# A change to a kernel

A Trainium2 kernel in raw Bass. Each change is traced through the code before it is run; then its result is given, and at the end why.

## The inputs

From the reference program:

~~~python
D_MODEL = 1024
BATCH = 1
SEQ = 256
DEPTH = 2
HEAD_DIM = 64
CONV_CH = 256
CONV_K = 31
SC_CH = 256
SC_K = 3
SWA_Q_HEADS = 4
SWA_KV_HEADS = 2
WINDOW = 128
BLOCK = 128
FOX_HEADS = 4
N_BUCKETS = 32
MAX_DISTANCE = 128
D_FF = 2816
N_BRANCH = 4
EPS = 1e-6
NEG_INF = -1e30
SWA_COLS = (SWA_Q_HEADS + 2 * SWA_KV_HEADS) * HEAD_DIM
FOX_COLS = 3 * FOX_HEADS * HEAD_DIM + FOX_HEADS
_SIZES = (CONV_CH, CONV_CH,
          SC_CH, SC_CH, SC_CH,
          SWA_Q_HEADS * HEAD_DIM, SWA_KV_HEADS * HEAD_DIM, SWA_KV_HEADS * HEAD_DIM,
          FOX_HEADS * HEAD_DIM, FOX_HEADS * HEAD_DIM, FOX_HEADS * HEAD_DIM, FOX_HEADS,
          N_BRANCH * D_MODEL)
SPLITS = tuple(int(s) for s in np.cumsum(_SIZES)[:-1])
IN_COLS = int(sum(_SIZES))
DEPTH_2 = 4
N_MIXERS = 3
MEM_LEN = 256
DA_HEADS = 8
DA_QK_DIM = 64
DA_V_DIM = 2 * DA_QK_DIM
Q_BLOCK = 128
REL_BUCKETS = 32
REL_MAX_DIST = 128
HG_EXPAND = 128
HG_HEADS = D_MODEL // HG_EXPAND
HG_V_DIM = D_MODEL // HG_HEADS
def setup_inputs(seed=0):
    out = dict(first_inputs(seed))
    for name, value in second_inputs(seed + 1).items():
        if name != "x":
            out[name + "_2"] = value
    return out
def setup_inputs(seed=0):
    import zlib
    import numpy as np
    out = dict(_drawn_inputs(seed))
    spreads = {}
    factors = {'conf_ln_b': 3.394,
     'swa_q_norm': 5.982,
     'swa_k_norm': 6.171,
     'swa_sink': 3.17,
     'fox_q_norm': 4.54,
     'fox_k_norm': 4.076,
     'norm_cross_2': 8.0,
     'norm_ffn_2': 3.164,
     'norm_mem_2': 8.0,
     'norm_final_2': 2.804,
     'da_lk1_2': 4.837,
     'da_lk2_2': 8.0,
     'da_subln_2': 4.53,
     'hg_lower_bounds_2': 6.729,
     'hg_onorm_2': 7.809,
     'sg_vnorm_2': 8.0}
    for name, (base, spread) in spreads.items():
        noise = np.random.default_rng([zlib.crc32(name.encode()), seed]).standard_normal(out[name].shape)
        drawn = base * np.exp(spread * noise) if base else spread * noise
        out[name] = __import__('jax').numpy.asarray(drawn.astype(out[name].dtype))
    for name, factor in factors.items():
        out[name] = (out[name] * factor).astype(out[name].dtype)
    return out
~~~

## The kernel

This version passes the check below. Parts that the changes do not touch are left out, as marked.

~~~python
import math
import numpy as np
import concourse.bass as bass
from concourse import mybir
F32 = mybir.dt.float32
F32R = mybir.dt.float32r
I32 = mybir.dt.int32
ALU = mybir.AluOpType
ACT = mybir.ActivationFunctionType
AX = mybir.AxisListType
P = 128
T = 256
TB = T // P
D = 1024
KD = D // P
DFF = 2816
FP = DFF // 256
UW = 2048
RING = 4
LEAD = RING - 1
L1, L2 = 2, 4
HD = 64
CK, SK = 31, 3
NB = 32
PERIOD = 384
# ... lines 26 to 32 left out
UNITS = L1 * (2 * 3 * FP + 34) + sum({"diff": 16, "hgrn": 20, "sgu": 12}[m] + 16 + 3 * FP for m in MIXERS)
# ... lines 34 to 51 left out
PCOL, NPAR = param_columns()
CCOL = {"ident": (0, P), "causal": (P, T), "reset64": (P + T, T), "reset128": (P + 2 * T, T),
# ... lines 54 to 80 left out
    for n, last in enumerate((128, 256)):
# ... lines 82 to 84 left out
def build(nc, w_units, params_d, consts_d, hot_d, rel_d, x_d, mem_d, ws_d, bs_d, out_d,
          table_d, units=UNITS, stop_after=None):
# ... lines 87 to 93 left out
    raw = sb("raw", RING * UW)
    wh = sb("wh", RING * UW, F32R)
# ... lines 96 to 98 left out
    ah = sb("ah", KD * T, F32R)
    al = sb("al", KD * T, F32R)
    full = sb("full", KD * T)
    mh = sb("mh", KD * T, F32R)
    ml = sb("ml", KD * T, F32R)
    par = sb("par", NPAR)
    con = sb("con", NCONST)
    ones = sb("ones", T)
# ... lines 107 to 116 left out
    def w(name, first, width, dt=F32):
        assert first + width <= WORK
        return sb(name, width, dt, offset=work_at + 4 * first)
# ... lines 120 to 123 left out
    sp = w("sp", 1088, 2 * (SK - 1 + T))
# ... lines 125 to 128 left out
    cum = w("cum", 10824, 3 * T)
    sq1 = w("sq1", 11592, 512)
# ... lines 131 to 136 stand in the diff
    bias2 = w("bias2", 6144, 2048)
    prob2 = w("prob2", 8192, 2048)
# ... lines 139 to 142 left out
    hv = w("hv", 6144, 2048)
    hg = w("hg", 8192, 2048)
# ... lines 145 to 155 stand in the diff
    memx = w("memx", 8192, 2048)
    def chunks(t, n=KD):
        return t[:, 0:n * T].rearrange("p (c t) -> p c t", c=n)
    def pcol(name, c=0, width=1, rows=P):
        first, size = PCOL[name]
        assert c + width <= size
        return par[0:rows, first + c:first + c + width]
    def ccol(name):
        first, size = CCOL[name]
        return con[:, first:first + size]
    ident = ccol("ident")
    G = [nc.alloc_psum_tensor(f"G{i}", [P, 512], F32) for i in range(4)]
    S = [nc.alloc_psum_tensor(f"S{i}", [P, 1024], F32) for i in range(2)]
    sem = {}
    def semaphore(name):
        sem[name] = nc.alloc_semaphore(name)
        return sem[name]
    raw_landed = [semaphore(f"raw_landed{i}") for i in range(RING)]
# ... lines 174 to 180 stand in the diff
    ones_ready = semaphore("ones_ready")
    squares_ready = semaphore("squares_ready")
    sums_ready = semaphore("sums_ready")
    input_squared = semaphore("input_squared")
    added = semaphore("added")
# ... lines 186 to 191 left out
    acts_ready = semaphore("acts_ready")
# ... lines 193 to 196 left out
    x_ready = semaphore("x_ready")
# ... lines 198 to 211 left out
    pe_to_vec = semaphore("pe_to_vec")
    cum_copied = semaphore("cum_copied")
    vec_step = semaphore("vec_step")
    act_step = semaphore("act_step")
    table_out = semaphore("table_out")
    bias_in = semaphore("bias_in")
# ... lines 218 to 224 stand in the diff
        def __init__(self):
            self.taken, self.given, self.last = {}, {}, None
        def next(self, s, k=1):
            self.taken[s.name] = self.taken.get(s.name, 0) + k
            return self.taken[s.name]
        def one(self, s):
            self.given[s.name] = self.given.get(s.name, 0) + 1
            self.last = s
            return 1
        def sofar(self, s):
            return self.given[s.name]
        def latest(self):
            return self.last, self.given[self.last.name]
# ... lines 238 to 240 left out
    for i, kind in enumerate(MIXERS):
# ... lines 242 to 246 left out
    def segments(count, peel):
        loops = (count - peel) // RING
        return count - loops * RING, loops
# ... lines 250 to 254 left out
        return [dict(nk=T, turn=range(4), frees=exp_ready) for g in range(2)]
# ... lines 256 to 274 stand in the diff
                    sp.dma_start(raw[:, j * UW:(j + 1) * UW], w_units[i * RING + j, :, :])\
                        .then_inc(raw_landed[j], 16)
            for c2 in range(KD // 2):
                sp.wait_ge(result, c2 + 1)
# ... lines 279 to 285 stand in the diff
                pool.wait_ge(high_ready, n + 1)
                pool.tensor_tensor(wl[:, j * UW:(j + 1) * UW], raw[:, j * UW:(j + 1) * UW],
                                   wh[:, j * UW:(j + 1) * UW].bitcast(F32), ALU.subtract)\
# ... lines 289 to 293 left out
        def _(pe):
            c = Seen()
            unit = [0]
            gbank, sbank = [0], [0]
# ... lines 298 to 319 left out
            def features(out, j, xh, xl, fcs=2, col=256):
                for fc in range(fcs):
                    for k in range(KD):
                        parts = [(wcut(wh, j, k * 256 + fc * P, P), wcut(wl, j, k * 256 + fc * P, P),
# ... lines 324 to 340 stand in the diff
                    if k % 2 == 0:
                        pe.wait_ge(acts, c.next(acts))
                    for tb in range(TB):
# ... lines 344 to 348 left out
            def tokens(out, j, xh, xl, first=0, width=256, base=0):
                for tb in range(TB):
                    parts = [(xh[:, k * T + tb * P:k * T + tb * P + P], xl[:, k * T + tb * P:k * T + tb * P + P],
                              wcut(wh, j, k * 256 + first, width), wcut(wl, j, k * 256 + first, width))
# ... lines 353 to 366 stand in the diff
                        ins = tokens_by_input(out, j, xh, xl, first)
                    else:
                        ins = tokens(out, j, xh, xl)
                    ins.then_inc(unit_done, 1)
                    unit[0] += 1
# ... lines 372 to 379 left out
            def keep_warm(n):
                k = gbank[0]
                if k - len(G) in gfree:
                    pe.wait_ge(*gfree[k - len(G)])
                for _ in range(n):
                    pe.matmul(G[k % len(G)][:, 0:P], ones[:, 0:P], ones[:, 0:P], start=True, stop=True)
# ... lines 386 to 395 stand in the diff
                pe.wait_ge(squares_ready, c.next(squares_ready))
# ... lines 397 to 400 left out
            def ffn():
                n0 = unit[0]
                s0, v0 = expect.get("silu_ready", 0), expect.get("gated", 0)
                g0 = gbank[0]
                def unit_of(j, u, n, free):
# ... lines 406 to 412 left out
                    ins.then_inc(unit_done, 1)
                head, loops = segments(2 * FP, 4)
# ... lines 415 to 452 left out
                head, loops = segments(FP - 2, 1)
# ... lines 454 to 506 left out
            def head_norm(src, warm):
                out = s_bank(mean_used)
                for k in range(KD):
                    if k % 4 == 0:
                        pe.wait_ge(squares_ready, c.next(squares_ready))
                    ins = pe.matmul(out[0:KD, 0:T], pick[:, KD - 1 - k:2 * KD - 1 - k],
                                    src[:, k * T:(k + 1) * T], start=k == 0, stop=k == KD - 1)
                ins.then_inc(sums_ready, 1)
                keep_warm(warm)
                pe.wait_ge(vec_to_pe, c.next(vec_to_pe))
                for half in range(2):
                    out = s_bank(copied)
                    for k in range(4):
                        hot = ident[0:KD, 4 * half + k:4 * half + k + 1].to_broadcast([KD, P])
                        ins = pe.matmul(out[:, k * T:(k + 1) * T], hot, root[0:KD, 0:T], start=True, stop=True)
                    ins.then_inc(pe_to_vec, 1)
                keep_warm(WARM["head_norm"])
# ... lines 524 to 531 left out
            def mix1(l):
# ... lines 533 to 574 left out
                def score(g, out):
                    kind, qb = ("swa", g) if g < 2 else ("fox", g - 2)
# ... lines 577 to 593 left out
                def values(g, pt):
                    kind, qb = ("swa", g) if g < 2 else ("fox", g - 2)
# ... lines 596 to 631 left out
            def diff(i):
# ... lines 633 to 641 left out
                pe.matmul(out[:, 0:2], ones[0:HD, 0:P], small[0:HD, 16:18], start=True, stop=True)\
                    .then_inc(pe_to_vec, 1)
# ... lines 644 to 660 left out
                def between(g):
                    if g % 2 == 0 and g < 6:
                        projection(2, copied, ah, al)
# ... lines 664 to 670 stand in the diff
                projection(2, copied, ah, al)
                projection(4, act_out, ah, al)
                projection(4, copied, ah, al, kind="tokens")
# ... lines 674 to 680 left out
                ins.then_inc(pe_to_vec, 1)
                keep_warm(WARM["gating"])
                for _ in LEVELS:
                    pe.wait_ge(vec_to_pe, c.next(vec_to_pe))
                    for half in range(2):
# ... lines 686 to 690 left out
                        ins.then_inc(pe_to_vec, 1)
                    keep_warm(WARM["level"])
                pe.wait_ge(vec_to_pe, c.next(vec_to_pe))
                for half in range(2):
                    out = s_bank(copied)
                    for hh in range(4):
                        h = 4 * half + hh
                        for tb in range(2):
                            o = out[:, (2 * hh + tb) * P:(2 * hh + tb + 1) * P]
                            ins = pe.matmul(o, hv[:, tb * D + h * P:tb * D + (h + 1) * P],
                                            logf[:, (2 * h + tb) * P:(2 * h + tb + 1) * P],
                                            start=True, stop=tb == 0)
                            if tb == 1:
                                ins = pe.matmul(o, hv[:, h * P:(h + 1) * P], root[:, h * P:(h + 1) * P],
# ... lines 705 to 711 stand in the diff
                projection(2, act_out, ah, al, kind="tokens")
                projection(4, act_out, ah, al)
                keep_warm(WARM["gating"])
                pe.wait_ge(vec_to_pe, c.next(vec_to_pe))
                for n in range(2):
                    out = s_bank(copied)
                    for g in range(8):
                        ins = pe.matmul(out[:, g * P:(g + 1) * P], sv[:, n * D + g * P:n * D + (g + 1) * P],
# ... lines 720 to 726 stand in the diff
                projection(2, copied, mh, ml)
                projection(4, copied, mh, ml, kind="tokens")
                projection(4, copied, ah, al, acts_ready)
# ... lines 730 to 738 left out
                def values(g, pt):
                    for half in range(2):
                        out = g_bank(mixed_in)
                        for n in range(4):
                            f = 4 * half + n
                            ins = pv(out[:, n * P:(n + 1) * P],
# ... lines 745 to 751 stand in the diff
                                onehot[0:NB + 1, n * PERIOD:(n + 1) * PERIOD], start=True, stop=True)
            ins.then_inc(pe_to_vec, 1)
            gbank[0] = 2
# ... lines 755 to 766 left out
        def _(act):
            c = Seen()
# ... lines 769 to 774 stand in the diff
                return G[(gbank[0] - 1) % len(G)]
            def s_next():
                sbank[0] += 1
                return S[(sbank[0] - 1) % len(S)]
            def high(n, j, turn):
                act.wait_ge(raw_landed[j], 16 * turn + 16)
                if not isinstance(n, int) or n >= RING:
                    act.wait_ge(unit_done, n + (1 - RING))
                act.activation(wh[:, j * UW:(j + 1) * UW], raw[:, j * UW:(j + 1) * UW], ACT.Copy)\
                    .then_inc(high_ready, 1)
            def step(k=1):
                for _ in range(k):
                    n = unit[0] + LEAD
                    if early[0]:
                        early[0] = 0
                    elif n < units:
                        high(n, n % RING, n // RING)
                    unit[0] += 1
            def warm(func):
                act.wait_ge(*c.latest())
                act.activation(small[:, 90:91], small[:, 91:92], func).then_inc(act_step, c.one(act_step))
            def squares(src, updated=True):
                for k in range(KD // 2):
                    if updated:
                        act.wait_ge(x_ready, c.next(x_ready))
# ... lines 800 to 823 stand in the diff
                act.wait_ge(*c.latest())
                warm(ACT.Sqrt)
# ... lines 826 to 842 left out
            def cut(dst=ah, pairs=range(KD // 2), src=full):
                for k in pairs:
                    act.wait_ge(full_ready, c.next(full_ready))
                    act.activation(dst[:, k * 512:(k + 1) * 512], src[:, k * 512:(k + 1) * 512],
                                          ACT.Copy).then_inc(acts_high, c.one(acts_high))
# ... lines 848 to 857 left out
                        .then_inc(act_out, c.one(act_out))
# ... lines 859 to 869 stand in the diff
                def pair(u, p, n, turn_a, turn_b, wait):
# ... lines 871 to 882 left out
                with act.Fori(0, loops) as i:
                    for u in (head, head + 2):
                        n = n0 + u
# ... lines 886 to 897 stand in the diff
                if loops - last > 0:
                    with act.Fori(0, loops - last) as i:
                        for j in range(RING):
# ... lines 901 to 906 stand in the diff
                    act.wait_ge(max_ready, c.next(max_ready))
# ... lines 908 to 934 left out
            def mix1(l):
# ... lines 936 to 990 left out
                    branch_part(k)
# ... lines 992 to 998 stand in the diff
                    act.dma_start(memx[:, :], mem_d).then_inc(memory_in, 16)
# ... lines 1000 to 1014 left out
                for k in range(2):
                    act.activation(prob2[:, k * 1024:(k + 1) * 1024], full[:, k * 1024:(k + 1) * 1024],
# ... lines 1017 to 1034 stand in the diff
                act.wait_ge(vec_to_act, c.next(vec_to_act))
                act.activation(he[:, 0:32], he[:, 0:32], ACT.Exp).then_inc(act_to_vec, c.one(act_to_vec))
# ... lines 1037 to 1042 left out
                act.wait_ge(*c.latest())
                act.activation(he[:, :], he[:, :], ACT.Exp, scale=-1.0).then_inc(act_step, c.one(act_step))
                act.wait_ge(*c.latest())
# ... lines 1046 to 1049 left out
                act.wait_ge(*c.latest())
                act.activation(he[:, :], he[:, :], ACT.Exp, scale=-1.0).then_inc(act_step, c.one(act_step))
                act.wait_ge(*c.latest())
# ... lines 1053 to 1065 left out
                for k in range(2):
                    act.activation(he[:, k * 1024:(k + 1) * 1024], hq[:, k * 1024:(k + 1) * 1024],
# ... lines 1068 to 1076 stand in the diff
                act.dma_start(sbs[:, :], bs_d.to_broadcast([P, 1024])).then_inc(bias_in, 16)
                input_root()
                act.wait_ge(vec_to_act, c.next(vec_to_act))
                for u in range(4):
                    step()
                    act.wait_ge(unit_done, unit[0])
# ... lines 1083 to 1089 left out
                act.wait_ge(*c.latest())
# ... lines 1091 to 1093 left out
                ins.then_inc(act_step, c.one(act_step))
                act.wait_ge(*c.latest())
# ... lines 1096 to 1114 stand in the diff
            unit = [0]
            gbank, sbank = [2], [0]
# ... lines 1117 to 1119 left out
            def s_next():
                sbank[0] += 1
                return S[(sbank[0] - 1) % len(S)]
            def step(k=1):
                unit[0] += k
            def bc(ap, n):
                return ap.unsqueeze(2).to_broadcast([ap.shape[0], ap.shape[1], n])
            flag = small[:, 92:93]
            def low(k, src, dsth, dstl):
                dve.wait_ge(acts_high, c.next(acts_high))
                dve.tensor_tensor(dstl[:, k * 512:(k + 1) * 512], src[:, k * 512:(k + 1) * 512],
                                     dsth[:, k * 512:(k + 1) * 512].bitcast(F32), ALU.subtract)\
                    .then_inc(acts_ready, c.one(acts_ready))
            def reciprocal_root(scale, n=1, dst=root, spare=None):
# ... lines 1134 to 1149 left out
                dve.scalar_tensor_tensor(r, t, 1.5, r, ALU.add, ALU.mult).then_inc(vec_step, c.one(vec_step))
                dve.wait_ge(vec_step, c.sofar(vec_step))
            def norm(src, gain, dsth=ah, dstl=al, dst=full):
                reciprocal_root(1.0 / D)
                for k in range(KD // 2):
# ... lines 1155 to 1160 left out
                    dve.wait_ge(*c.latest())
                    if k:
# ... lines 1163 to 1180 stand in the diff
                t, half, bank = root[:, 0:n], root[:, n:2 * n], s_next()[:, 0:n]
# ... lines 1182 to 1190 left out
                dve.scalar_tensor_tensor(rr, t, 1.5, rr, ALU.add, ALU.mult).then_inc(vec_step, c.one(vec_step))
# ... lines 1192 to 1197 left out
            def scale_units(count):
                for _ in range(count):
                    step()
                    dve.wait_ge(unit_done, unit[0])
                    bank = pairs(g_next()[:, :])
                    dve.tensor_tensor(bank, bank, along, ALU.mult).then_inc(scaled, c.one(scaled))
            def lows(src=full, dsth=ah, dstl=al):
                for k in range(KD // 2):
                    low(k, src, dsth, dstl)
            def copy_units(count, dst, tokens=False, memory=False):
                for u in range(count):
                    step()
                    dve.wait_ge(unit_done, unit[0])
# ... lines 1211 to 1218 left out
            def passed(count):
# ... lines 1220 to 1235 stand in the diff
                    s = (u // 2) % 2
                    sg, hf = full[:, s * 512:(s + 1) * 512], full[:, D + s * 512:D + (s + 1) * 512]
                    gate, value = G[(g0 + u - 1) % 4][:, :], G[(g0 + u) % 4][:, :]
                    dve.wait_ge(unit_done, n)
                    dve.tensor_tensor(pairs(gate), pairs(gate), along, ALU.mult).then_inc(scaled, 1)
                    dve.wait_ge(unit_done, n + 1)
# ... lines 1242 to 1253 left out
                head, loops = segments(2 * FP, 4)
# ... lines 1255 to 1259 left out
                for s, k in ((gated_ready, r0), (gated, v0), (gated_high, h0), (scaled, m0), (up_scaled, w0)):
                    c.given[s.name] = k + FP
# ... lines 1262 to 1276 stand in the diff
                def peak(g):
                    bank = banks[g] = s_next()
# ... lines 1279 to 1282 left out
                    dve.wait_ge(*c.latest())
                    if with_bias is not None:
# ... lines 1285 to 1288 left out
                        dve.wait_ge(*c.latest())
# ... lines 1290 to 1370 left out
            def mix1(l):
# ... lines 1372 to 1482 left out
                def place(g, k, bank):
                    first, qb = (4, g) if g < 2 else (6, g - 2)
# ... lines 1485 to 1526 left out
            def diff(i):
# ... lines 1528 to 1567 left out
                def between(g):
                    if g % 2 == 0 and g < 6:
# ... lines 1570 to 1572 left out
                        dve.wait_ge(*c.latest())
                        dve.memset(flag, 0.0).then_inc(vec_to_pe, c.one(vec_to_pe))
                attention(groups_diff(), with_bias, prob2, pt2, 0.125, place, combine=small[:, 80:81],
                          between=between)
                dve.wait_ge(*c.latest())
# ... lines 1578 to 1580 left out
                def chunk(k, r):
                    f = full[:, k * T:(k + 1) * T]
# ... lines 1583 to 1589 stand in the diff
                r, half, t = root[0:rows, 0:T], root[0:rows, T:2 * T], root[0:rows, 2 * T:3 * T]
# ... lines 1591 to 1594 left out
                dve.wait_ge(vec_step, c.sofar(vec_step))
# ... lines 1596 to 1602 stand in the diff
                    bank = s_next()
                    for k in range(4):
                        chunk(4 * half + k, bank[:, k * T:(k + 1) * T])
# ... lines 1606 to 1612 stand in the diff
                input_root()
# ... lines 1614 to 1616 left out
                dve.wait_ge(*c.latest())
                dve.memset(flag, 0.0).then_inc(vec_to_pe, c.one(vec_to_pe))
# ... lines 1619 to 1623 left out
                dve.wait_ge(*c.latest())
                for k in range(4):
# ... lines 1626 to 1632 stand in the diff
                input_root()
                lb4 = pcol("lb", 0, KD * 4).rearrange("p (c l) -> p c l", l=4)
                e4 = he[:, 0:32].rearrange("p (c l) -> p c l", l=4)
                dve.wait_ge(*c.latest())
# ... lines 1637 to 1642 left out
                dve.tensor_reduce(he[:, 32:40], e4, AX.X, ALU.add).then_inc(vec_step, c.one(vec_step))
# ... lines 1644 to 1651 left out
                for l in range(1, i + 1):
                    dve.tensor_tensor(lb, lb, e4[:, :, l], ALU.add).then_inc(vec_step, c.one(vec_step))
# ... lines 1654 to 1740 left out
                for k, lv in enumerate(LEVELS):
# ... lines 1742 to 1749 left out
                    for half in range(2):
                        dve.wait_ge(pe_to_vec, c.next(pe_to_vec))
# ... lines 1752 to 1755 left out
                dve.wait_ge(*c.latest())
                dve.memset(flag, 0.0).then_inc(vec_to_pe, c.one(vec_to_pe))
                for half in range(2):
                    dve.wait_ge(pe_to_vec, c.next(pe_to_vec))
                    dve.tensor_copy(hq[:, half * 1024:(half + 1) * 1024], s_next()[:, :])\
                        .then_inc(copied, c.one(copied))
                dve.wait_ge(*c.latest())
                dve.memset(flag, 0.0).then_inc(vec_to_act, c.one(vec_to_act))
                def chunk(k, r):
                    h, f = hq[:, k * T:(k + 1) * T], full[:, k * T:(k + 1) * T]
                    dve.tensor_tensor(h, h, r, ALU.mult).then_inc(vec_step, c.one(vec_step))
# ... lines 1767 to 1773 stand in the diff
                input_root()
                dve.memset(flag, 0.0).then_inc(vec_to_act, c.one(vec_to_act))
# ... lines 1776 to 1791 left out
                for n in range(2):
                    dve.wait_ge(pe_to_vec, c.next(pe_to_vec))
# ... lines 1794 to 1798 left out
                    dve.tensor_tensor(t, t, sbs[:, :], ALU.add).then_inc(vec_step, c.one(vec_step))
# ... lines 1800 to 1803 left out
                for k in range(4):
# ... lines 1805 to 1811 stand in the diff
            dve.wait_ge(vec_step, c.sofar(vec_step))
# ... lines 1813 to 1822 left out
            dve.memset(small[:, :], 1.0).then_inc(vec_step, c.one(vec_step))
# ... lines 1824 to 1838 stand in the diff
                    dve.wait_ge(consts_in, 16)
                    dve.wait_ge(table_out, 2 * 16)
                    consts[0] = True
# ... lines 1842 to 1847 stand in the diff
                dve.scalar_tensor_tensor(full[:, q * T:(q + 1) * T], x[:, q * T:(q + 1) * T],
# ... lines 1849 to 1874 left out
    for i, kind in enumerate(MIXERS):
# ... lines 1876 to 1890 left out
def parameters(v):
    out = np.zeros((P, NPAR), np.float32)
    def put(name, a):
        first, width = PCOL[name]
# ... lines 1895 to 1948 left out
~~~

## The check

Each version is built for the chip and then run in the instruction-level simulator with its race detector on. The run must end, and the outputs must be finite and agree with the reference within bounds. A version can fail by a data race, a semaphore race, a deadlock, NaN or inf, wrong values, a read of memory that it has not written, or a refusal by the build. The simulator fills memory that was never written with NaN and refuses most reads of bytes that still belong to an earlier tile. The race detector takes semaphore waits and drains, with what follows from them, as order. Queue order serves between TensorE's matmuls and transposes, except in the row-tile case below; on another engine it does not order a compute instruction's write after an earlier compute instruction's read, whatever the distance. It also counts as data races, when nothing orders them, two engines on one PSUM bank and 32-partition quadrant, reads included; two matmuls from different row tiles of one tiling mode into one bank and quadrant; and two Pool instructions in which different Q7 cores both read or both write the same 16 partitions, the cores being counted from each operand's start partition. A wait on an engine's compute instruction covers its earlier compute instructions. Most reads of SBUF or PSUM bytes last written under another tensor's name are refused, padding included.

## Change 1, to the kernel above

~~~diff
--- before.py
+++ after.py
@@ -131,6 +131,7 @@
     merged = w("merged", 0, 2048)
     pb = w("pb", 2048, 2048)
     bh, bl = mh, ml
+    oh, ol = w("oh", 0, 2048, F32R), w("ol", 2048, 2048, F32R)
     qf = w("qf", 0, 2048)
     kf = w("kf", 2048, 2048)
     vt = w("vt", 4096, 2048)
@@ -145,11 +146,13 @@
     he = w("he", 10240, 2048)
     qd = sb("qd", 2048, F32, offset=acts_at)
     kd = sb("kd", 2048, F32, offset=acts_at + 4 * 2048)
+    hoh, hol = w("hoh", 4096, 2048, F32R), w("hol", 8192, 2048, F32R)
     su = w("su", 0, 2048)
     sv = w("sv", 2048, 2048)
     swt = w("swt", 4096, 1024)
     sbs = w("sbs", 5120, 1024)
     stm = w("stm", 6144, 2048)
+    soh, sol = w("soh", 8192, 2048, F32R), w("sol", 10240, 2048, F32R)
     onehot = w("onehot", 10480, 2 * PERIOD)
     rel = w("rel", 11248, 16)
     trow = w("trow", 11264, 2 * PERIOD)
@@ -174,7 +177,8 @@
     high_ready = semaphore("high_ready")
     low_ready = semaphore("low_ready")
     unit_done = semaphore("unit_done")
-    x_in = semaphore("x_in")
+    x_in = [semaphore(f"x_in{k}") for k in range(KD // 2)]
+    par_in = semaphore("par_in")
     tables_in = semaphore("tables_in")
     consts_in = semaphore("consts_in")
     memory_in = semaphore("memory_in")
@@ -218,7 +222,6 @@
     trow_ready = semaphore("trow_ready")
     gate_used = semaphore("gate_used")
     columns_done = semaphore("columns_done")
-    inputs_free = semaphore("inputs_free")
     result = semaphore("result")
     stored = semaphore("stored")
     class Seen:
@@ -256,19 +259,15 @@
     with nc.Block() as block:
         @block.sync
         def _(sp):
-            sp.dma_start(x[:, :], x_d).then_inc(x_in, 16)
-            sp.dma_start(par[:, :], params_d).then_inc(x_in, 16)
+            sp.dma_start(par[:, :], params_d).then_inc(par_in, 16)
+            for k in range(KD // 2):
+                sp.dma_start(x[:, k * 512:(k + 1) * 512], x_d[:, k * 512:(k + 1) * 512]).then_inc(x_in[k], 16)
             sp.dma_start(raw[:, 0:UW], w_units[0, :, :]).then_inc(raw_landed[0], 16)
             sp.dma_start(onehot[0:NB + 1, :], hot_d).then_inc(tables_in, 16)
             sp.dma_start(rel[0:NB + 1, 0:12], rel_d).then_inc(tables_in, 16)
             for n in range(1, RING):
                 sp.dma_start(raw[:, n * UW:(n + 1) * UW], w_units[n, :, :]).then_inc(raw_landed[n], 16)
             sp.dma_start(con[:, :], consts_d).then_inc(consts_in, 16)
-            sp.wait_ge(trow_ready, 2)
-            for n, heads, first in ((0, 4, 0), (1, 8, 4)):
-                sp.dma_start(table_d[first:first + heads, :, :],
-                             trow[first:first + heads, n * PERIOD:(n + 1) * PERIOD]
-                             .unsqueeze(1).to_broadcast([heads, P, PERIOD])).then_inc(table_out, 16)
             with sp.Fori(1, units // RING) as i:
                 for j in range(RING):
                     sp.wait_ge(low_ready, RING * i + (j + 1 - RING))
@@ -279,7 +278,6 @@
                 sp.dma_start(out_d[:, 512 * c2:512 * (c2 + 1)], full[:, 512 * c2:512 * (c2 + 1)])\
                     .then_inc(stored, 16)
             sp.wait_ge(stored, 16 * (KD // 2))
-            sp.wait_ge(table_out, 2 * 16)
         @block.gpsimd
         def _(pool):
             def low(n, j):
@@ -324,17 +322,15 @@
                                   xh[:, k * T:(k + 1) * T], xl[:, k * T:(k + 1) * T])]
                         ins = product(out[:, fc * col:fc * col + T], parts, k == 0, k == KD - 1)
                 return ins
-            def features_by_input(out, j, xh, xl, acts=None, release=False):
+            def features_by_input(out, j, xh, xl, acts):
                 for k in range(KD):
-                    if acts is not None and k % 2 == 0:
+                    if k % 2 == 0:
                         pe.wait_ge(acts, c.next(acts))
                     for fc in range(2):
                         parts = [(wcut(wh, j, k * 256 + fc * P, P), wcut(wl, j, k * 256 + fc * P, P),
                                   xh[:, k * T:(k + 1) * T], xl[:, k * T:(k + 1) * T])]
                         ins = product(out[:, fc * 256:fc * 256 + T], parts, k == 0 and fc == 0, k == KD - 1,
                                       skip_group_check=True)
-                    if release and k % 2 == 1 and k < KD - 1:
-                        ins.then_inc(inputs_free, 1)
                 return ins
             def tokens_by_input(out, j, xh, xl, acts):
                 for k in range(KD):
@@ -353,14 +349,14 @@
                              for k in range(KD)]
                     ins = product(out[:, base + tb * width:base + (tb + 1) * width], parts, True, True)
                 return ins
-            def projection(count, by, xh, xl, acts=None, kind="features", release=False):
+            def projection(count, by, xh, xl, acts=None, kind="features"):
                 for u in range(count):
                     j = unit[0] % RING
                     out = g_bank(by)
                     pe.wait_ge(low_ready, unit[0] + 1)
-                    first, freeing = acts if u == 0 else None, release and u == count - 1
-                    if kind == "features" and (first is not None or freeing):
-                        ins = features_by_input(out, j, xh, xl, first, freeing)
+                    first = acts if u == 0 else None
+                    if kind == "features" and first is not None:
+                        ins = features_by_input(out, j, xh, xl, first)
                     elif kind == "features":
                         ins = features(out, j, xh, xl)
                     elif first is not None:
@@ -386,10 +382,12 @@
             def row_sums():
                 out = s_bank(mean_used)
                 pe.wait_ge(added, c.next(added))
-                pe.matmul(out[:, 0:T], ones[:, 0:P], full[:, 0:T], start=True, stop=True)
+                for k in range(2):
+                    pe.matmul(out[:, 0:T], ones[:, 0:P], full[:, k * T:(k + 1) * T], start=k == 0, stop=k == 1)
                 for tb in range(TB):
-                    ins = pe.matmul(out[:, T + tb:T + tb + 1], full[:, tb * P:(tb + 1) * P], ones[:, 0:1],
-                                    start=True, stop=True)
+                    for k in range(2):
+                        ins = pe.matmul(out[:, T + tb:T + tb + 1], full[:, k * T + tb * P:k * T + (tb + 1) * P],
+                                        ones[:, 0:1], start=k == 0, stop=k == 1)
                 ins.then_inc(sums_ready, 1)
             def block_sums(matrix, src, n):
                 out = s_bank(mean_used)
@@ -664,7 +662,7 @@
                         pe.wait_ge(vec_to_pe, c.next(vec_to_pe))
                 attention(groups_diff(), score, values, prob2, pt2, between)
                 head_norm(prob2, WARM["head_norm"])
-                projection(4, x_ready, ah, al, acts_ready, release=True)
+                projection(4, x_ready, oh, ol, acts_ready)
             def hgrn(i):
                 projection(2, copied, ah, al, acts_ready)
                 row_sums()
@@ -705,7 +703,7 @@
                                                 start=False, stop=True)
                     ins.then_inc(pe_to_vec, 1)
                 head_norm(he, WARM["head_norm"])
-                projection(4, x_ready, ah, al, acts_ready, release=True)
+                projection(4, x_ready, hoh, hol, acts_ready)
             def sgu(i):
                 projection(2, act_out, ah, al, acts_ready, kind="tokens")
                 row_sums()
@@ -720,7 +718,7 @@
                                         swt[:, g * P:(g + 1) * P], start=True, stop=True)
                     ins.then_inc(pe_to_vec, 1)
                 keep_warm(WARM["gating"])
-                projection(4, x_ready, ah, al, acts_ready, release=True)
+                projection(4, x_ready, soh, sol, acts_ready)
             def cross(i):
                 projection(2, copied, mh, ml)
                 row_sums()
@@ -745,7 +743,7 @@
                                      lambda kc: vt[:, kc * D + f * P:kc * D + (f + 1) * P], pt, f // 2, T)
                         ins.then_inc(mixed, 1)
                 attention(groups_cross(), score, values, prob2, pt2)
-                projection(4, x_ready, ah, al, acts_ready, release=True)
+                projection(4, x_ready, oh, ol, acts_ready)
             pe.wait_ge(tables_in, 2 * 16)
             for n in range(2):
                 ins = pe.matmul(G[n][0:12, 0:PERIOD], rel[0:NB + 1, 0:12],
@@ -769,6 +767,7 @@
             unit = [0]
             early = [0]
             inputs_read = [0]
+            owed = [0]
             gbank, sbank = [2], [0]
             def g_next():
                 gbank[0] += 1
@@ -800,24 +799,32 @@
                     act.activation(full[:, k * 512:(k + 1) * 512], src[:, k * 512:(k + 1) * 512],
                                           ACT.Square).then_inc(squares_ready, c.one(squares_ready))
                 warm(ACT.Sqrt)
+            def first_high(n):
+                act.wait_ge(raw_landed[n], 16)
+                act.activation(wh[:, n * UW:(n + 1) * UW], raw[:, n * UW:(n + 1) * UW], ACT.Copy)\
+                    .then_inc(high_ready, 1)
             def cut_input(gain):
                 if inputs_read[0]:
                     act.wait_ge(unit_done, inputs_read[0])
                 for k in range(KD // 2):
-                    if not inputs_read[0] and unit[0]:
-                        if k < KD // 2 - 1:
-                            act.wait_ge(inputs_free, c.next(inputs_free))
-                        else:
-                            act.wait_ge(unit_done, unit[0])
                     act.wait_ge(x_ready, c.next(x_ready))
                     for q in (2 * k, 2 * k + 1):
                         ins = act.activation(ah[:, q * T:(q + 1) * T], x[:, q * T:(q + 1) * T], ACT.Copy,
                                              scale=pcol(gain, q))
                     ins.then_inc(acts_high, c.one(acts_high))
-                for k in range(2):
-                    ins = act.activation(full[:, k * 1024:(k + 1) * 1024], x[:, k * 1024:(k + 1) * 1024],
-                                         ACT.Square)
-                ins.then_inc(input_squared, c.one(input_squared))
+                    if owed[0] and owed[0] >= KD // 2 - k:
+                        owed[0] -= 1
+                        step()
+                first_sum = S[sbank[0] % len(S)]
+                if not unit[0]:
+                    first_high(0)
+                    first_high(1)
+                for k in range(KD // 2):
+                    to = full[:, k * 512:(k + 1) * 512] if k else first_sum[:, 512:1024]
+                    act.activation(to, x[:, k * 512:(k + 1) * 512], ACT.Square)\
+                        .then_inc(input_squared, c.one(input_squared))
+                if not unit[0]:
+                    first_high(2)
                 if unit[0] + LEAD < units:
                     high(unit[0] + LEAD, (unit[0] + LEAD) % RING, (unit[0] + LEAD) // RING)
                 early[0] = 1
@@ -859,11 +866,16 @@
             def passed(count):
                 step(count)
                 gbank[0] += count
+            def out_units():
+                owed[0] = KD // 2
+                gbank[0] += KD // 2
             def ffn(gain):
                 n0, v0, m0 = unit[0], c.taken.get("gated", 0), c.taken.get("scaled", 0)
                 cut_input(gain)
                 input_root()
                 warm(ACT.Silu)
+                if not n0:
+                    send_tables()
                 early[0] = 0
                 g0 = gbank[0]
                 head, loops = segments(2 * FP, 4)
@@ -886,12 +898,12 @@
                         pair(u, 2 * i + u // 2, RING * i + n, i + (n + LEAD) // RING,
                              i + (n + LEAD + 1) // RING, True)
                 unit[0] += 2 * FP
-                inputs_read[0] = unit[0]
                 gbank[0] += 2 * FP
                 c.next(gated, FP)
                 c.next(scaled, FP)
                 sbank[0] += 2
-                head, loops = segments(FP, 0)
+                inputs_read[0] = unit[0]
+                head, loops = segments(FP - 1, 0)
                 step(head)
                 n = unit[0] + LEAD
                 last = 1 if n + RING * loops > units else 0
@@ -901,6 +913,7 @@
                             high(RING * i + (n + j), (n + j) % RING, i + (n + j) // RING)
                 unit[0] += RING * (loops - last)
                 step(RING * last)
+                owed[0] = 1
             def exps(groups, probs, scale, sink=None, between=None, late=False):
                 def exp(g):
                     spec, bank = groups[g], s_next()
@@ -992,7 +1005,7 @@
                 c.next(gate_used, 2)
                 cut(bh, src=merged)
                 inputs_read[0] = unit[0]
-                passed(4)
+                out_units()
             def diff(i):
                 cut_input(f"norm_mix{i}")
                 if i == 0:
@@ -1017,18 +1030,18 @@
                                    ACT.Square).then_inc(squares_ready, 1)
                 inverse_root(1, 1.0 / P, rows=KD)
                 sbank[0] += 2
-                cut()
-                inputs_read[0] = 0
-                passed(4)
+                inputs_read[0] = unit[0]
+                cut(oh)
+                out_units()
             def cross(i):
                 cut_input(f"norm_cross{i}")
                 passed(2)
                 input_root()
                 passed(2 + 4 + 4)
+                inputs_read[0] = unit[0]
                 exps([dict(s, outs=2) for s in groups_cross()], prob2, 1.0 / 16)
-                cut()
-                inputs_read[0] = 0
-                passed(4)
+                cut(oh)
+                out_units()
             def hgrn(i):
                 cut_input(f"norm_mix{i}")
                 input_root()
@@ -1068,9 +1081,9 @@
                                    ACT.Square).then_inc(squares_ready, 1)
                 inverse_root(1, 1.0 / P, rows=KD)
                 sbank[0] += 2
-                cut()
-                inputs_read[0] = 0
-                passed(4)
+                inputs_read[0] = unit[0]
+                cut(hoh)
+                out_units()
             def sgu(i):
                 cut_input(f"norm_mix{i}")
                 act.dma_start(swt[:, :], ws_d).then_inc(bias_in, 16)
@@ -1096,19 +1109,22 @@
                 act.activation(small[:, 20:22], small[:, 20:22], ACT.Sqrt, scale=1.0 / D,
                                       bias=small[:, 0:1]).then_inc(act_to_vec, c.one(act_to_vec))
                 sbank[0] += 2
-                cut()
-                inputs_read[0] = 0
-                passed(4)
+                inputs_read[0] = unit[0]
+                cut(soh)
+                out_units()
+            def send_tables():
+                act.wait_ge(trow_ready, 2)
+                for n, heads, first in ((0, 4, 0), (1, 8, 4)):
+                    act.dma_start(table_d[first:first + heads, :, :],
+                                  trow[first:first + heads, n * PERIOD:(n + 1) * PERIOD]
+                                  .unsqueeze(1).to_broadcast([heads, P, PERIOD])).then_inc(table_out, 16)
             act.wait_ge(ones_ready, 3)
-            act.wait_ge(x_in, 2 * 16)
-            for n in range(LEAD):
-                act.wait_ge(raw_landed[n], 16)
-                act.activation(wh[:, n * UW:(n + 1) * UW], raw[:, n * UW:(n + 1) * UW], ACT.Copy)\
-                    .then_inc(high_ready, 1)
+            act.wait_ge(par_in, 16)
             for kind, blk, l, which in stages:
                 {"ffn": lambda: ffn(ffn_params(blk, l, which)[0]), "mix1": lambda: mix1(l), "diff": lambda: diff(l),
                  "hgrn": lambda: hgrn(l), "sgu": lambda: sgu(l), "cross": lambda: cross(l)}[kind]()
             norm(x, None)
+            act.wait_ge(table_out, 2 * 16)
         @block.vector
         def _(dve):
             c = Seen()
@@ -1163,18 +1179,26 @@
                         low(k - 1, dst, dsth, dstl)
                 low(KD // 2 - 1, dst, dsth, dstl)
             def cut_input(gain):
-                for k in range(KD // 2):
+                def low_part(k):
                     dve.wait_ge(acts_high, c.next(acts_high))
                     for q in (2 * k, 2 * k + 1):
                         ins = dve.scalar_tensor_tensor(al[:, q * T:(q + 1) * T], x[:, q * T:(q + 1) * T],
                                                        pcol(gain, q), ah[:, q * T:(q + 1) * T].bitcast(F32),
                                                        ALU.mult, ALU.subtract)
                     ins.then_inc(acts_ready, c.one(acts_ready))
+                for k in range(KD // 2):
+                    update[0](k)
+                    if k:
+                        low_part(k - 1)
+                low_part(KD // 2 - 1)
+                total = S[sbank[0] % len(S)][:, 512:1024]
                 dve.wait_ge(input_squared, c.next(input_squared))
-                for half in (1024, 512, 256):
-                    s = added if half == T else vec_step
-                    dve.tensor_tensor(full[:, 0:half], full[:, 0:half], full[:, half:2 * half], ALU.add)\
-                        .then_inc(s, c.one(s))
+                for k in range(1, KD // 2):
+                    dve.wait_ge(input_squared, c.next(input_squared))
+                    last = k == KD // 2 - 1
+                    s = added if last else vec_step
+                    dve.tensor_tensor(full[:, 0:512] if last else total, total, full[:, k * 512:(k + 1) * 512],
+                                      ALU.add).then_inc(s, c.one(s))
                     dve.wait_ge(s, c.sofar(s))
             def input_root():
                 n = T + TB
@@ -1220,16 +1244,27 @@
                 step(count)
                 gbank[0] += count
             def residual_units():
-                for u in range(4):
+                def one(u):
                     step()
                     dve.wait_ge(unit_done, unit[0])
                     xs = x[:, u * 512:(u + 1) * 512]
                     dve.tensor_tensor(xs, g_next()[:, :], xs, ALU.add).then_inc(x_ready, c.one(x_ready))
+                update[0] = one
+            def first_input(k):
+                dve.wait_ge(x_in[k], 16)
+                dve.wait_ge(*c.latest())
+                dve.memset(flag, 0.0).then_inc(x_ready, c.one(x_ready))
+            update = [first_input]
             def ffn(gain, factor):
                 r0, s0, v0 = (c.given.get("gated_ready", 0), c.taken.get("silu_ready", 0),
                               c.given.get("gated", 0))
                 h0, m0, w0 = (c.given.get(s, 0) for s in ("gated_high", "scaled", "up_scaled"))
                 cut_input(gain)
+                if not unit[0]:
+                    dve.wait_ge(pe_to_vec, c.next(pe_to_vec))
+                    for n in range(2):
+                        dve.tensor_copy(trow[0:12, n * PERIOD:(n + 1) * PERIOD], G[n][0:12, 0:PERIOD])\
+                            .then_inc(trow_ready, c.one(trow_ready))
                 input_root()
                 n0, g0 = unit[0], gbank[0]
                 def pair(u, p, n, at_p, static):
@@ -1262,15 +1297,16 @@
                 c.next(silu_ready, FP)
                 unit[0] += 3 * FP
                 gbank[0] += 2 * FP
-                y = [s_next(), s_next()]
-                for k in range(KD // 2):
+                y, done = [s_next(), s_next()], unit[0]
+                def one(k):
                     if k < KD // 2 - 1:
                         dve.wait_ge(columns_done, c.next(columns_done))
                     else:
-                        dve.wait_ge(unit_done, unit[0])
+                        dve.wait_ge(unit_done, done)
                     xs = x[:, k * 512:(k + 1) * 512]
                     dve.scalar_tensor_tensor(xs, y[k // 2][:, (k % 2) * 512:(k % 2 + 1) * 512], factor, xs,
                                                 ALU.mult, ALU.add).then_inc(x_ready, c.one(x_ready))
+                update[0] = one
             def attention(groups, with_bias, probs, pt, scale, place, sink=None, combine=None,
                           between=None, late=False):
                 banks = {}
@@ -1583,7 +1619,7 @@
                     s = full_ready if k % 2 else vec_step
                     dve.scalar_tensor_tensor(f, f, small[:, 81:82], r, ALU.mult, ALU.mult)\
                         .then_inc(s, c.one(s))
-                head_norm(chunk)
+                head_norm(chunk, oh, ol)
                 residual_units()
             def head_roots(rows, width):
                 bank = s_next()[0:rows, 0:T]
@@ -1596,7 +1632,7 @@
                 dve.tensor_tensor(t, t, half, ALU.mult).then_inc(vec_step, c.one(vec_step))
                 dve.wait_ge(vec_step, c.sofar(vec_step))
                 dve.scalar_tensor_tensor(r, t, 1.5, r, ALU.add, ALU.mult).then_inc(vec_to_pe, c.one(vec_to_pe))
-            def head_norm(chunk):
+            def head_norm(chunk, dsth, dstl):
                 head_roots(KD, P)
                 for half in range(2):
                     dve.wait_ge(pe_to_vec, c.next(pe_to_vec))
@@ -1606,7 +1642,7 @@
                     dve.wait_ge(*c.latest())
                     dve.memset(flag, 0.0).then_inc(copied, c.one(copied))
                     dve.wait_ge(copied, c.sofar(copied))
-                lows()
+                lows(full, dsth, dstl)
             def cross(i):
                 cut_input(f"norm_cross{i}")
                 copy_units(2, kf, memory=True)
@@ -1626,7 +1662,7 @@
                     dve.wait_ge(*c.latest())
                     dve.memset(flag, 0.0).then_inc(full_ready, c.one(full_ready))
                     dve.wait_ge(*c.latest())
-                lows()
+                lows(full, oh, ol)
                 residual_units()
             def hgrn(i):
                 cut_input(f"norm_mix{i}")
@@ -1767,7 +1803,7 @@
                     dve.wait_ge(vec_step, c.sofar(vec_step))
                     s = full_ready if k % 2 else vec_step
                     dve.scalar_tensor_tensor(f, h, pcol("onorm"), f, ALU.mult, ALU.mult).then_inc(s, c.one(s))
-                head_norm(chunk)
+                head_norm(chunk, hoh, hol)
                 residual_units()
             def sgu(i):
                 cut_input(f"norm_mix{i}")
@@ -1805,7 +1841,7 @@
                     dve.wait_ge(*c.latest())
                     dve.memset(flag, 0.0).then_inc(full_ready, c.one(full_ready))
                     dve.wait_ge(*c.latest())
-                lows()
+                lows(full, soh, sol)
                 residual_units()
             dve.memset(ones[:, :], 1.0).then_inc(ones_ready, c.one(ones_ready))
             dve.memset(pick[:, :], 0.0).then_inc(vec_step, c.one(vec_step))
@@ -1824,15 +1860,7 @@
             dve.wait_ge(vec_step, c.sofar(vec_step))
             dve.memset(small[:, 0:1], EPS).then_inc(ones_ready, c.one(ones_ready))
             dve.wait_ge(ones_ready, c.sofar(ones_ready))
-            dve.wait_ge(pe_to_vec, c.next(pe_to_vec))
-            for n in range(2):
-                dve.tensor_copy(trow[0:12, n * PERIOD:(n + 1) * PERIOD], G[n][0:12, 0:PERIOD])\
-                    .then_inc(trow_ready, c.one(trow_ready))
-            dve.wait_ge(x_in, 2 * 16)
-            for k in range(KD // 2):
-                dve.wait_ge(*c.latest())
-                dve.memset(flag, 0.0).then_inc(x_ready, c.one(x_ready))
-                dve.wait_ge(*c.latest())
+            dve.wait_ge(par_in, 16)
             consts = [False]
             for kind, blk, l, which in stages:
                 if kind != "ffn" and not consts[0]:
@@ -1842,6 +1870,8 @@
                 {"ffn": lambda: ffn(*ffn_params(blk, l, which)), "mix1": lambda: mix1(l),
                  "diff": lambda: diff(l), "hgrn": lambda: hgrn(l), "sgu": lambda: sgu(l),
                  "cross": lambda: cross(l)}[kind]()
+            for k in range(KD // 2):
+                update[0](k)
             reciprocal_root(1.0 / D)
             for q in range(KD):
                 s = result if q % 2 else vec_step
~~~

### Trace

**Step 1. Diff inventory.**
- Work buffers: `oh`/`ol` at 0/2048, `hoh`/`hol` at 4096/8192, `soh`/`sol` at 8192/10240, all F32R.
- Semaphores: `x_in` becomes four, `par_in` is new, `inputs_free` goes.
- Sync: x in four DMAs of 512 columns; the table DMAs leave this queue.
- TensorE: `release` goes; `row_sums` adds two 256-column halves; the output projections of diff, cross, hgrn and sgu read the new buffers.
- ScalarE: `owed`, `first_high`, squares into `first_sum` and `full`, `out_units`, `segments(FP - 1, 0)`, `send_tables`.
- VectorE: the x update is deferred through `update[0]` into the next `cut_input`; the square sum starts in PSUM; the `trow` copies move into the first ffn.

**Step 2. Space and names.** `sol` ends at 10240+2048 = 12288, exactly where `he` ends, so `WORK` admits it. Both halves of each pair are written under their own names: `cut(oh)`, `cut(hoh)`, `cut(soh)` write the high part, and `lows(full, oh, ol)` and its siblings write the low part. Four pieces of 512 fill all 2048 columns before TensorE reads each piece behind `acts_ready`.

**Step 3. Do the new buffers overwrite live data?** In diff and cross, 0..4095 held `qf` and `kf`. Score matmuls have been consumed by VectorE before it sends the `full_ready` that `cut` waits on. In hgrn, `hol` covers `hg` and `he` starts only at 10240, so `hv` (6144..8191) and `he` are untouched. The exact address of `hq` is left out; piece k of `cut` waits for the `full_ready` of pair k, which follows the chunk reads of those columns. In sgu, `soh` starts where `stm` ends, 8192. The following stage is where TensorE may still read these buffers: `copy_units` writes only after `unit_done` for later units, and the printed ScalarE loads (`memx`, `swt`, `sbs`) follow a `cut_input` that waited for all four `x_ready`. Those follow the last output unit.

**Step 4. Is `ah` free when `cut_input` writes it?** `inputs_free` is gone. `inputs_read[0] = unit[0]` now stands before `out_units()`, and output units no longer read `ah`. `act.wait_ge(unit_done, inputs_read[0])` covers all readers of `ah`/`al`. VectorE writes `al` only behind `acts_high`, so it inherits the wait. hgrn's `qd`/`kd`, placed from `acts_at`, were consumed before its last units.

**Step 5. Can the deferred updates deadlock?** Take output units u0..u0+3. ScalarE has stepped to u0, so highs through u0+2 exist. VectorE: `update(0)` waits `unit_done` u0+1 and gives `x_ready`. ScalarE k=0 writes `ah`, then `owed` 4 >= 4 steps: high of u0+3, which waits `unit_done` u0, already met. VectorE then does `update(1)`, `low_part(0)`, `update(2)`, `low_part(1)`, `update(3)`. Each `low_part(k)` needs only `acts_high` k, which needs `x_ready` k. TensorE reaches u0+3 with its high issued at k=0. No cycle.

**Step 6. The ffn tail.** `segments(10, 0)` gives head 2, loops 2; 2+8 = 10 steps, and `owed` 1 makes 11 = FP. The owed step fires at k=3, since 1 >= 4-3. It prepares unit e+2 where e is the stage end, and the early high gives e+3. In the last ffn, after the head unit = units-9 and n = units-6; n+8 > units, so last = 1. The hardware loop covers units-6..units-3, `step(4)` adds units-2 and units-1. The step still owed at the end has nothing to load. `done` freezes the unit count for the deferred read of `y[1]`, and the final explicit loop of `update[0](k)` supplies the last four `x_ready`.

**Step 7. Squares in PSUM.** `first_sum` is the second 2 KiB bank of the S tensor that `row_sums` takes next. ScalarE writes it after four `x_ready`; VectorE has then finished both `y` tensors or the head/attention banks. At that time TensorE works in G banks or waits on `added`. VectorE waits `input_squared` 1, then 2, 3, 4, with `wait_ge(s, ...)` after each add. Each add has one PSUM input and one SBUF input, which is legal. The last add writes `full[:, 0:512]` and signals `added`. ScalarE and VectorE never meet in that bank: ScalarE writes it once, before the first increment.
Do ScalarE and VectorE agree on the parity? Both read their counters at stage start, as the following `input_root` relies on them; VectorE's `y` calls `s_next` before the deferral.

**Step 8. `row_sums` values.** The total holds four pieces of [2 x 256] folded to 512 columns; k=0 and k=1 sum the two halves. The first group is closed before the column groups start in the same bank. By the Trainium skill's page on PSUM, `first_mm` clears bits, not data, so finished columns 0..255 remain; each column group runs k=0, k=1 without interruption. Correct.

**Step 9. First trip.** `par_in` is waited by both engines. `first_input(k)` waits `x_in[k]` 16, then gives `x_ready`; one semaphore per DMA avoids mixed increments. The flag rewrite waits on `c.latest()`, at k=2 `acts_ready` 1, which covers the previous memset. High order is 0, 1, 2, then early 3; `high_ready` keeps unit order.

**Step 10. `trow`.** TensorE gives `pe_to_vec` at start; VectorE takes it after `cut_input`, still its first `pe_to_vec` wait. Does TensorE overwrite G[0] meanwhile? It starts at `gbank` 2, so units 0 and 1 use G[2], G[3], and unit 2 wants G[0]. Formerly the copies preceded every `acts_ready`; now they come after. The guard would be a `gfree` entry for banks 0 and 1, in lines 755-766, left out. Each copy has its own `trow_ready` increment, which suits such an entry, yet the printed lines do not prove it. The place stays open. If it waits on `trow_ready`, no cycle arises, since VectorE needs only the initial matmuls there.

**Step 11. Table DMAs.** ScalarE waits `trow_ready` 2, sends both; VectorE waits `table_out` 32 before the first other stage, and ScalarE waits for it at the end. `trow` (11264..12031) was already live through ffn stages before, since only non-ffn stages waited for `table_out`. VectorE's deferred x updates follow that wait, so ScalarE's next `x_ready` implies it.

**Step 12. Weighing.** No printed line shows a fault. The riskiest new access by printed evidence is ScalarE's square into `first_sum`, closed by the four `act.wait_ge(x_ready, ...)`. The remaining doubt is a possible race on G[0]/G[1] whose guard is not printed. The forecast is a pass.

Verdict before the run: it passes the check (chance of passing: 77 in 100).

### Result

The version failed with a data race.

~~~text
RaceCondition: Single-core race (core 0)
READ(raw_49) without proper synchronization with prior op WRITE(raw_49) that updates raw_landed3 to 288, but this READ only waited on raw_landed3 >= 272. The prior op is SDMA packets on HWDGE queue of SP (qSPDynamicHW) engines 0,1,2,3,4,5,6,7,8,9,10,11,12,13,14,15 (#79 on engine 0).
Prior Instruction I-166 :  SP DMACopy out=[dt.float32@raw_49_set+6144:[[8192, 128], [1, 2048]], R64[SP_bcreg0_lo:SP_bcreg0_hi]] in=[dt.float32@w_units_set:R[SP_tmp_164][[2048, 128], [1, 2048]], R64[SP_bcreg0_lo:SP_bcreg0_hi]] queue=qSPDynamicHW mode=Copy oob_is_err=True cce_op=AluOpType.bypass single_packet=False ant_dge_precooked=True  update:S[raw_landed3]+=16
Current Instruction I-19999 : ACT Activation wait:S[unit_done]>=64 out=[dt.float32r@wh_50_set+6144:[[8192, 128], [1, 2048]]] in=[dt.float32@raw_49_set+6144:[[8192, 128], [1, 2048]], 0, 1, 0] func=ActivationFunctionType.Copy  update:S[high_ready]++1
~~~

## Trying a fix

The message's reader, ScalarE's `high`, waits `unit_done` 64 and `raw_landed3` 272: both mean n=67. The writer's 288 is unit 71, issued at `low_ready` 68, after unit 67 had been converted; this is a second conversion of 67. The change's `out_units()` replaces `passed(4)` and leaves those four steps to the next `cut_input`, yet ScalarE's `ffn` still reads `n0 = unit[0]` before that call. By `UNITS`, ffn and mix1 take 33+34=67 units, so `n0` is likely 63 instead of 67, and the left-out `pair` likely asks for 63+LEAD+1=67 instead of 71. A repair must take `n0` after the owed steps; moving that line keeps the deferral and mends every ffn, also behind cross. VectorE's `ffn` already reads `n0` after `cut_input`.

~~~diff
--- before.py
+++ after.py
@@ -871,6 +871,6 @@
                 gbank[0] += KD // 2
             def ffn(gain):
+                cut_input(gain)
                 n0, v0, m0 = unit[0], c.taken.get("gated", 0), c.taken.get("scaled", 0)
-                cut_input(gain)
                 input_root()
                 warm(ACT.Silu)
~~~

After the move, `n0` includes the four owed steps, so the ffn continues behind the early high and converts each unit once. In the first ffn nothing is owed: `n0` stays 0 and `send_tables()` still runs. `cut_input` takes neither `gated` nor `scaled`, so `v0` and `m0` keep their values. The remaining risk is a second fault in later stages, where `oh`, `hoh` and `soh` share space with buffers on left-out lines; a pass is expected. Chance of passing: 83 in 100.

The patched version passed the check.

The run confirms the cause and the patch cures the fault. It adds no wait and gives up no part of the change: the owed steps stay inside `cut_input`, and only the reading of the counter moves. The run does not show the stage order or the body of `pair`; for both the try guessed at left-out lines and said so. The patched version was not run on a chip. The try's "must" is too strict: `unit[0] + owed[0]`, read before `cut_input(gain)`, would give `n0` the same number, since the call takes every owed step.

## Why change 1 failed

The deciding rule is that a load may refill a slot only after the last read of its contents. `low_ready` carries that order to SP only while each unit is cast once; a repeated cast lies outside it. Before the change `passed(4)` advanced `unit[0]` ahead of `ffn`, so `n0` was current. From the code, a chip would be harmed too (not run): the repeated cast can read a slot being refilled, rewrites `wh` and adds a false `high_ready`.

The trace in hindsight. No step visited `n0, v0, m0 = unit[0], c.taken.get("gated", 0), c.taken.get("scaled", 0)`, printed as context directly above `cut_input(gain)`. Step 5 worked out that the owed steps run inside `cut_input`, and step 6 followed the owed count at the end of `ffn`. Both counted casts without asking who had already copied `unit[0]`. Step 5's "No cycle" holds for the handoff, but the walk stopped before the ffn's own loop.

Running a border where four steps are owed, with numbers, would have shown it. In the first ffn `owed[0]` is 0 and both readings are 0, so the first trip in step 9 could not expose it. VectorE's `n0, g0 = unit[0], gbank[0]` stands after its `cut_input`, a printed contrast.

Step 12's "No printed line shows a fault" is false. Its doubt about G[0] and G[1] concerns the late `trow` copies, which the patched version keeps unchanged, and that version passed the check.

To carry over. When a change defers counter steps into a helper, check every copy of that counter taken before the helper is called. Run the border from a stage that leaves steps owed, since on entry to the first stage none are owed.
